# A change to a kernel

A Trainium2 kernel in raw Bass. Each change is traced through the code before it is run; then its result is given, and at the end why.

## The inputs

From the reference program:

~~~python
D_MODEL = 2048
BATCH = 1
SEQ = 256
DEPTH = 2
CHUNK = 64
Q_BLOCK = 128
N_MEM = 256
MAX_OFFSET = 4096
H_A = 4
DK_A = 64
DV_A = 2 * DK_A
H_B = 6
D_B = 128
FORGET_BIAS_CENTRE = 2.0
H_C = 6
Q_LORA = 512
KV_LORA = 256
D_NOPE = 64
D_ROPE = 32
DV_C = 128
ROPE_THETA = 10000.0
D_MIX = H_A * DV_A + H_B * D_B + H_C * DV_C
SPLIT_SIZES = (H_A * 2 * DK_A, H_A * 2 * DK_A, H_A * DV_A,
               H_B * D_B, H_B * D_B, H_B * D_B, H_B,
               Q_LORA, KV_LORA, D_ROPE)
D_IN = 2 * H_A * 2 * DK_A + H_A * DV_A + 3 * H_B * D_B + H_B + Q_LORA + KV_LORA + D_ROPE
N_BUCKETS = 32
MAX_DISTANCE = 512
H_X = 4
D_X = 128
D_FF = 4096
CONV_W = 3
EPS = 1e-6
NEG_INF = -1e30
kernel_name = "hymba_style_diff_fox_mla_streaming_trunk"
_drawn_inputs = setup_inputs
def setup_inputs(seed: int = 0) -> dict:
    key = jax.random.key(seed)
    ks = jax.random.split(key, 22)
    f32 = jnp.float32
    def nrm(k, shape, scale):
        return jax.random.normal(k, shape, f32) * scale
    def gain(k, shape):
        return 1.0 + 0.05 * jax.random.normal(k, shape, f32)
    x = nrm(ks[0], (BATCH, SEQ, D_MODEL), 1.0)
    mem = nrm(ks[1], (BATCH, N_MEM, D_MODEL), 1.0)
    offset = jax.random.randint(ks[2], (BATCH, 1), 0, MAX_OFFSET, dtype=jnp.int32)
    positions = offset + jnp.arange(SEQ, dtype=jnp.int32)[None, :]
    rel_bias = nrm(ks[3], (N_BUCKETS, H_A), 0.5)
    w_in = nrm(ks[4], (DEPTH, D_MODEL, D_IN), D_MODEL ** -0.5)
    b_forget = FORGET_BIAS_CENTRE + 0.5 * jax.random.normal(ks[5], (DEPTH, H_B), f32)
    lam = nrm(ks[6], (DEPTH, 4, DK_A), 0.1)
    q_norm = gain(ks[7], (DEPTH, Q_LORA))
    kv_norm = gain(ks[8], (DEPTH, KV_LORA))
    w_uq = nrm(ks[9], (DEPTH, Q_LORA, H_C * (D_NOPE + D_ROPE)), Q_LORA ** -0.5)
    w_ukv = nrm(ks[10], (DEPTH, KV_LORA, H_C * (D_NOPE + DV_C)), KV_LORA ** -0.5)
    head_norm = gain(ks[11], (DEPTH, D_MIX))
    w_out = nrm(ks[12], (DEPTH, D_MIX, D_MODEL), D_MIX ** -0.5)
    norm_gains = gain(ks[13], (DEPTH, 6, D_MODEL))
    mem_norm = gain(ks[14], (DEPTH, D_MODEL))
    wq_x = nrm(ks[15], (DEPTH, D_MODEL, H_X * D_X), D_MODEL ** -0.5)
    wkv_x = nrm(ks[16], (DEPTH, D_MODEL, 2 * H_X * D_X), D_MODEL ** -0.5)
    wo_x = nrm(ks[17], (DEPTH, H_X * D_X, D_MODEL), (H_X * D_X) ** -0.5)
    w_up = nrm(ks[18], (DEPTH, D_MODEL, 2 * D_FF), D_MODEL ** -0.5)
    conv_w = nrm(ks[19], (DEPTH, CONV_W, 2 * D_FF), CONV_W ** -0.5)
    conv_b = nrm(ks[20], (DEPTH, 2 * D_FF), 0.02)
    w_down = nrm(ks[21], (DEPTH, D_FF, D_MODEL), D_FF ** -0.5)
    return {"x": x, "mem": mem, "positions": positions, "rel_bias": rel_bias,
            "w_in": w_in, "b_forget": b_forget, "lam": lam, "q_norm": q_norm,
            "kv_norm": kv_norm, "w_uq": w_uq, "w_ukv": w_ukv, "head_norm": head_norm,
            "w_out": w_out, "norm_gains": norm_gains, "mem_norm": mem_norm,
            "wq_x": wq_x, "wkv_x": wkv_x, "wo_x": wo_x, "w_up": w_up,
            "conv_w": conv_w, "conv_b": conv_b, "w_down": w_down}
def setup_inputs(seed=0):
    import zlib
    import numpy as np
    out = dict(_drawn_inputs(seed))
    spreads = {}
    factors = {'conv_b': 2.82}
    for name, (base, spread) in spreads.items():
        noise = np.random.default_rng([zlib.crc32(name.encode()), seed]).standard_normal(out[name].shape)
        drawn = base * np.exp(spread * noise) if base else spread * noise
        out[name] = jnp.asarray(drawn.astype(out[name].dtype))
    for name, factor in factors.items():
        out[name] = (out[name] * factor).astype(out[name].dtype)
    return out
~~~

## The kernel

This version passes the check below. Parts that the changes do not touch are left out, as marked.

~~~python
from contextlib import ExitStack
import numpy as np
import concourse.bass as bass
from concourse import mybir
F32 = mybir.dt.float32
F32R = mybir.dt.float32r
BF16 = mybir.dt.bfloat16
I32 = mybir.dt.int32
ALU = mybir.AluOpType
ACT = mybir.ActivationFunctionType
AX = mybir.AxisListType.X
P = 128
D, SEQ, DEPTH = 2048, 256, 2
TB = SEQ // P
KC = D // P
H_A, DK_A, H_B, D_B, H_C = 4, 64, 6, 128, 6
# ... lines 17 to 20 left out
HEADS = H_A + H_B + H_C
# ... lines 22 to 27 left out
W_IN_GROUPS = [
# ... lines 29 to 37 left out
N_IN = sum(g[2] for g in W_IN_GROUPS)
P_OUT = N_IN
P_MEMK = P_OUT + 32
P_WQ = P_MEMK + 8
# ... lines 42 to 44 left out
UPG = 16
# ... lines 46 to 64 left out
C_FSGN = C_H1 + DEPTH * KC
C_FSUB, C_FLO, C_FA, C_FONE, C_FNEG, C_FPOS = [C_FSGN + 1 + i for i in range(5)] + [C_FSGN + 6 + H_B]
NCONST = C_FPOS + H_B
# ... lines 68 to 70 left out
HEAD_SEQ = [("C", h) for h in range(H_C)] + [("B", h) for h in range(H_B)] + [("A", h) for h in range(H_A)]
# ... lines 72 to 77 left out
BATCHES = {H_A + H_B: (HEADS, H_C - 1), H_A: (H_A + H_B, H_C + H_B - 1), 0: (H_A, HEADS - 1)}
# ... lines 79 to 113 left out
def layer_steps(layer):
    after = {}
    def at(p, *steps):
        after.setdefault(p, []).extend(steps)
    ends = {}
    p = 0
    for gi, (name, _, n, _, _) in enumerate(W_IN_GROUPS):
        p += n
        ends[name] = p - 1
        at((10 if layer else 12) if name == "cq" else p - 1, ("evac", gi))
    if layer == 0:
        at(4, ("params",))
        at(5, ("tables",))
        at(7, ("x_stats", 0, 0))
# ... lines 128 to 134 stand in the diff
            at(p + 3, ("bias", i))
        for i, p in enumerate((7, 12, 14, 19)):
            at(p, ("trig", i))
    at(12 if layer else 14, ("latent", "squares_q"))
    for i, part in ((0, "squares"), (2 if layer else 3, "rstd"), (4 if layer else 5, "scale"), (5, "rope_k")):
# ... lines 140 to 142 left out
    for i, part in enumerate(("abs", "exp", "one", "ln", "log_f")):
# ... lines 144 to 171 left out
    at(o_at[-1], ("osq", HEADS - 1), ("load_gain", 0), ("onorm", 0))
    at(98, ("head_T", 6), ("head_T", 7))
    at(99, ("load_mem",))
    at(P_OUT + 13, ("evac", G_OUT))
    at(P_OUT + 15, ("evac", G_OUT + 1))
    for i in range(8):
        at(P_OUT + 18 + i, ("mem_T", i))
    if layer == 0:
        at(P_OUT + 2, ("load_mem_rows",))
# ... lines 181 to 187 stand in the diff
    at(P_MEMK + 7, ("evac", G_MEMK + 1))
    for i in range(8):
        at(P_MEMK + i // 2, ("upd", 0, i))
        at(P_MEMK + 3 + i // 2, ("h2", i))
# ... lines 192 to 198 stand in the diff
        at(P_MEMV + (0 if h < 2 else 1), ("XS", h))
        at(P_MEMV + 1 + h, ("XN", h))
        at(P_MEMV + 3 + h, ("XT", h))
# ... lines 202 to 206 left out
    for p in range(P_UP - 2):
        if layer > 0 and p < 8:
            continue
        if layer > 0 and p == 8:
            steps += LAYER_TURN
        steps.append(("mm", p))
        steps.extend(sorted(after.get(p, []), key=lambda s: s[0] != "evac"))
# ... lines 214 to 230 left out
    _, kind, _, ch, w = W_IN_GROUPS[gi]
# ... lines 232 to 236 left out
    for layer in range(DEPTH):
# ... lines 238 to 248 left out
GROUP = {g[0]: i for i, g in enumerate(W_IN_GROUPS)}
# ... lines 250 to 269 left out
        self.eng, self.sem, self.n = eng, sem, 0
    def done(self, ins):
        ins.then_inc(self.sem, 1)
        self.n += 1
        self.eng.wait_ge(self.sem, self.n)
def build(nc, stream, x_in, x_t_in, mem_in, mem_t_in, pos_in, consts_in, cols_in, rows_in, lam_in, gains_in, out):
    with ExitStack() as ctx:
        def sem(name):
            return ctx.enter_context(nc.semaphore(name))
        base = (nc.sbuf_base + 31) // 32 * 32
        K = 1024
        def sb(name, shape, off, dt=F32):
            n = int(np.prod(shape[1:])) * (2 if dt == BF16 else 4)
            assert base + off + n <= nc.sbuf_usable_end, (name, off, n)
            return nc.alloc_sbuf_tensor_at(name, shape, dt, offset=base + off)
# ... lines 285 to 291 left out
        BIG = 112 * K
        qa_t = sb("qa_t", [P, 4, SEQ], BIG)
        ka_t = sb("ka_t", [P, 4, SEQ], BIG + 4 * K)
        qb_t = sb("qb_t", [P, 6, SEQ], BIG + 8 * K)
        kb_t = sb("kb_t", [P, 6, SEQ], BIG + 14 * K)
# ... lines 297 to 302 left out
        o_t = sb("o_t", [P, HEADS, 2, SEQ], BIG, F32R)
# ... lines 304 to 306 left out
        k_cat = sb("k_cat", [P, TB, H_C, DQ_C], BIG + 12 * K + 768)
        rope_a = sb("rope_a", [P, TB, H_C, HR], BIG + 17 * K + 512)
        rope_b = sb("rope_b", [P, TB, H_C, HR], BIG + 18 * K + 256)
        rope_c = sb("rope_c", [P, TB, H_C, HR], BIG + 19 * K)
# ... lines 311 to 318 stand in the diff
        past_edge = sb("past_edge", [P, SEQ], BIG + 24 * K)
        dtab = sb("dtab", [P, 3, H_A], BIG + 25 * K)
        dpart = sb("dpart", [P, 3, H_A], BIG + 25 * K + 64, BF16)
# ... lines 322 to 335 left out
        act_t = sb("act_t", [P, 2 * KC, 2, SEQ], BIG, F32R)
        gain_f = sb("gain_f", [P, D], 176 * K)
        y_f = sb("y_f", [P, 8, TB, 256], 96 * K)
# ... lines 339 to 346 stand in the diff
        rm_t = sb("rm_t", [P, SEQ], SCR + 12 * K)
        junk_o = sb("junk_o", [P, TB, P], SCR + 15 * K)
        up_lo = sb("up_lo", [P, 4, SEQ], SCR)
        up_u = sb("up_u", [P, 4, SEQ], SCR + 4 * K)
        up_c = sb("up_c", [P, 4, SEQ], SCR + 8 * K)
        up_g = sb("up_g", [P, 2, SEQ], SCR + 12 * K)
        up_a = sb("up_a", [P, 2, SEQ], SCR + 14 * K)
# ... lines 354 to 359 left out
        mask_b = small("mask_b", [P, 384])
        mask_c = small("mask_c", [P, 384])
        ident = small("ident", [P, P])
        r_t = small("r_t", [P, SEQ])
        cols = small("cols", [P, NCOL])
        rows = small("rows", [P, NROW])
        consts = small("consts", [P, NCONST])
# ... lines 367 to 378 left out
        rst_x = small("rst_x", [P, TB])
        rst_m = small("rst_m", [P, TB])
# ... lines 381 to 394 left out
        z_f = small("z_f", [P, TB, H_B])
        e_f = small("e_f", [P, TB, H_B])
        z_w = small("z_w", [P, TB, 4, 32])
# ... lines 398 to 417 left out
        rstx_ready = sem("rstx_ready")
        rstm_ready = sem("rstm_ready")
# ... lines 420 to 458 left out
        f_abs = sem("f_abs")
        f_exp = sem("f_exp")
# ... lines 461 to 467 stand in the diff
        osq_ready = sem("osq_ready")
        on_ready = sem("on_ready")
        xm_ready = sem("xm_ready")
        xpn_ready = sem("xpn_ready")
        up_free = [sem(f"up_free{i}") for i in range(2)]
# ... lines 473 to 491 left out
        def acc_read(l, g):
            return acc_free[acc_slot(l, g)], (l * NGROUPS + g) // 2 + 2
        def item_read(l, item):
            w = ITEM[(l, item)]
            return bank_free[w % 4], w // 4 + 2
        def item_done(l, item):
            return bank_done, ITEM[(l, item)] + 1
# ... lines 499 to 516 left out
        def tsplit_job(item, layer):
            kind, i = item
            two = [2 * i, 2 * i + 1]
            if kind in ("h1", "h1_0", "h1_1"):
                at = C_H1 + layer * KC
                return h_t, two, [consts[:, at + c:at + c + 1] for c in two]
            if kind == "h2":
# ... lines 524 to 529 left out
                heads = HEAD_ORDER[2 * i:2 * i + 2]
                return o_t, heads, [cols[:, CHEAD + h:CHEAD + h + 1] for h in heads]
            if kind == "latent_T":
# ... lines 533 to 538 stand in the diff
        def _(sp):
            sp.dma_start(raw[:, 0, :], stream[0]).then_inc(landed[0], 16)
            sp.dma_start(x_t[:, 0:2, :], x_t_in[:, 0:2, :]).then_inc(x_t_here[0], 16)
# ... lines 542 to 577 left out
        def _(pe):
            pe.sem_inc(split_free, SPL)
# ... lines 580 to 592 left out
            for l in range(DEPTH):
# ... lines 594 to 604 left out
                def nat_mm(g, slot, c0, src, chunks, width, first, last, col=0, woff=0, tbs=range(TB)):
                    hi = w_hi[:, slot, woff:woff + len(chunks) * width].rearrange("p (c n) -> p c n", n=width)
                    lo = w_lo[:, slot, woff:woff + len(chunks) * width].rearrange("p (c n) -> p c n", n=width)
                    for j, c in enumerate(chunks):
                        f, e = first and j == 0, last and j == len(chunks) - 1
                        for tb in tbs:
                            dst = acc(l, g, tb)[:, col:col + width]
# ... lines 612 to 629 left out
                def tile_ready(item):
                    pe.wait_ge(*item_read(l, item))
# ... lines 632 to 663 left out
                                tile_ready(("h1", j))
# ... lines 665 to 713 left out
                def piece(p):
# ... lines 715 to 723 left out
                    elif p < P_MEMV:
                        k, j = (p - P_MEMK) // 4, (p - P_MEMK) % 4
                        src, tiles = (m_t, "mem_T") if k < 2 else (h2_t, "h2")
# ... lines 727 to 754 left out
                    else:
                        j = p - P_UP
                        if j == 0:
                            pe.wait_ge(*acc_read(l, G_WO + 2))
                            pe.wait_ge(up_free[0], l * (UPG // 2) + 1)
# ... lines 760 to 783 left out
                def x_tile(step):
# ... lines 785 to 789 left out
                    else:
                        pe.wait_ge(*x_block(l, {"h2": 0, "h3": 1}[kind], i))
                    x_transposes(take_bank(step), i)
                for step in LAYER_STEPS[l]:
# ... lines 794 to 831 left out
                    elif kind == "bias":
# ... lines 833 to 836 left out
                        for part in range(3):
                            for s in range(4):
                                mm = pe.matmul(b[32 * s:32 * s + 32, :], tab_bd[:, part, :], ind[:, i % 2, 512 * s:512 * s + 512],
# ... lines 840 to 853 stand in the diff
                        h = step[1]
                        pe.wait_ge(*acc_read(l, G_MEMK + h // 2))
                        pe.wait_ge(*acc_read(l, G_WQ + h // 2))
# ... lines 857 to 870 left out
                    elif kind == "XO":
# ... lines 872 to 874 left out
                        for h in range(H_X):
                            pe.wait_ge(*item_read(l, ("XT", h)))
# ... lines 877 to 879 left out
                        pe.wait_ge(*acc_read(l, G_MEMV))
# ... lines 881 to 884 left out
                    elif kind == "latent_T":
                        pe.wait_ge(c_scaled, l + 1)
                        b = take_bank(step)
                        for kk, c in enumerate(LATENT_CHUNKS[step[1]]):
                            src = cq[:, :, c * P:(c + 1) * P] if c < 4 else ckv[:, :, (c - 4) * P:(c - 3) * P]
# ... lines 890 to 892 left out
                    elif kind == "latent_qk_T":
# ... lines 894 to 896 left out
                        for a, src in enumerate((q_nat, k_cat)):
                            for tb in range(TB):
                                mm = pe.transpose(b[0:DQ_C, a * SEQ + tb * P:a * SEQ + (tb + 1) * P], src[:, tb, h, :], ident[:])
                        mm.then_inc(bank_done, 1)
                    elif kind == "forget_scan":
                        pe.wait_ge(lf_ready, l + 1)
                        b = take_bank(step)
                        for tb in range(TB):
                            mm = pe.transpose(b[:, tb * P:(tb + 1) * P], z_w[:, tb].rearrange("p g h -> p (g h)"), ident[:])
                        mm.then_inc(bank_done, 1)
                    elif kind == "S":
                        hk, h = HEAD_SEQ[step[1]]
                        if hk == "A":
                            pe.wait_ge(*acc_read(l, GROUP[f"qa{h // 2}"]))
                            pe.wait_ge(*acc_read(l, GROUP[f"ka{h // 2}"]))
# ... lines 912 to 918 stand in the diff
                            b = take_bank(("S", job))
                            m = job[1]
                            for tb, (o, nk) in enumerate(((0, P), (P, SEQ))):
                                dst, q = b[:, o:o + nk], slice(tb * P, (tb + 1) * P)
                                if hk == "A":
# ... lines 924 to 931 stand in the diff
                    elif kind == "T":
                        n = step[1]
                        slot = score_tile_slot(n)
# ... lines 935 to 939 left out
                        for t, o in enumerate((0, P, 2 * P)):
                            mm = pe.transpose(b[:, t * P:(t + 1) * P], s_sb[:, slot, o:o + P], ident[:])
                        mm.then_inc(bank_done, 1)
                    elif kind == "O":
                        n = step[1]
                        hk, h = HEAD_SEQ[n]
                        v = {"A": va, "B": vb, "C": vc}[hk]
                        for name in {"A": ["va"], "B": ["vb", "vbf"], "C": ["ukv0", "ukv1", "ukv2"]}[hk]:
                            pe.wait_ge(*acc_read(l, GROUP[name]))
                        pe.wait_ge(*item_read(l, ("T", n)))
# ... lines 950 to 968 left out
                for b in range(4):
                    if b != r_bank:
                        pe.wait_ge(*item_read(*LAST_ITEMS[(l, b)]))
                pe.wait_ge(up_free[1], l * (UPG // 2) + 1)
                for j in range(8):
                    up_piece(1, j, P_UP + 8 + j, last_bank=r_bank if j == 0 else None)
                pe.sem_inc(gate, 1)
                with pe.Fori(0, UPG // 2 - 1) as i:
                    for half in (0, 1):
                        pe.wait_ge(up_free[half], l * (UPG // 2) + i + 2)
                        for j in range(8):
                            up_piece(half, j, i * 16 + (P_UP + 16 + 8 * half + j))
                pe.wait_ge(up_free[0], l * (UPG // 2) + UPG // 2 + 1)
                for k in range(4):
                    g = G_DOWN + k
                    take_acc(g)
                    for j in range(16 if k < 3 else 14 if l < DEPTH - 1 else LAST_BY_TILE):
                        take_piece(P_DOWN + 16 * k + j)
                        if k == 0:
                            pe.wait_ge(act_ready, l * UPG + j + 1)
                        nat_mm(g, j % SPL, 0, act_t, [2 * j, 2 * j + 1], 512, j == 0, j == 15).then_inc(split_free, 1)
                pe.wait_ge(up_free[1], l * (UPG // 2) + UPG // 2 + 1)
# ... lines 991 to 995 left out
        def _(act):
            def split_hi(slot, rslot, landed_count, piece_count, width=PW):
                act.wait_ge(landed[rslot], landed_count)
                act.wait_ge(split_free, piece_count)
                act.activation(w_hi[:, slot, 0:width], raw[:, rslot, 0:width], ACT.Copy).then_inc(hi_ready, 1)
            act.dma_start(consts[:], consts_in).then_inc(first_here, 16)
# ... lines 1002 to 1013 left out
            def x_t_chunk(c):
                act.wait_ge(x_t_here[c // 2 if c < 4 else c // 4 + 1], 16)
                act.activation(h_t[:, c, 0, :], x_t[:, c, :], ACT.Copy, scale=tsplit_job(("h1", c // 2), 0)[2][c % 2]).then_inc(x_t_hi, 1)
            for p in range(SPL):
# ... lines 1018 to 1022 left out
                act.activation(w_hi[:, p, 0:512], raw[:, p, 0:512], ACT.Copy).then_inc(half_hi, 1)
                if p < 2:
                    x_t_chunk(2 * p)
                act.activation(w_hi[:, p, 512:1024], raw[:, p, 512:1024], ACT.Copy).then_inc(hi_ready, 1)
# ... lines 1027 to 1032 left out
            for l in range(DEPTH):
# ... lines 1034 to 1040 left out
                def read_bank(item):
                    act.wait_ge(*item_done(l, item))
                    return bank(l, item)
                def free_bank(ins, item):
                    ins.then_inc(bank_free[ITEM[(l, item)] % 4], 1)
# ... lines 1046 to 1103 left out
                for step in LAYER_STEPS[l]:
# ... lines 1105 to 1118 left out
                    elif kind == "evac":
# ... lines 1120 to 1126 left out
                        if gi == G_MEMV:
                            act.wait_ge(rstm_ready, 1)
                            act.wait_ge(memv_first, l + 1)
                            act.activation(vx[:, 0, :], acc(l, gi, 0), ACT.Copy, scale=rst_m[:, 0:1]).then_inc(vx_first, 1)
                            group_done(gi)
                            act.activation(vx[:, 1, :], acc(l, gi, 1), ACT.Copy, scale=rst_m[:, 1:2]).then_inc(acc_free[acc_slot(l, gi)], 1)
# ... lines 1133 to 1142 left out
                        if scaled:
                            act.wait_ge(rstx_ready, l * 3 + 1)
# ... lines 1145 to 1170 left out
                    elif kind == "bias":
                        i = step[1]
                        b = read_bank(step)
                        dst = bias_raw0[:, i, :] if i < 2 else bias_raw1[:, i - 2, :]
                        act.activation(dst, b, ACT.Copy).then_inc(bias_out, 1)
                        act.wait_ge(bias_out, i + 1)
                        act.sem_inc(bank_free[ITEM[(l, step)] % 4], 1)
                    elif kind == "y_scale":
                        tb = step[1]
                        act.wait_ge(root_ready, 2 * l + tb + 1)
                        for i in POOLED:
                            act.activation(y_a[:, i, tb, :], y_a[:, i, tb, :], ACT.Copy, scale=rst[:, tb:tb + 1]).then_inc(y_scaled, 1)
# ... lines 1183 to 1185 left out
                    elif step == ("latent", "squares_q"):
                        act.wait_ge(*acc_read(l, GROUP["cq"]))
# ... lines 1188 to 1191 left out
                    elif step == ("latent", "squares"):
                        act.wait_ge(*acc_read(l, GROUP["ckv"]))
# ... lines 1194 to 1197 left out
                    elif step == ("latent", "scale"):
                        act.wait_ge(rst_ready, l + 1)
                        for tb in range(TB):
                            act.activation(cq[:, tb, :], cq[:, tb, :], ACT.Copy, scale=rst[:, tb:tb + 1])
                        for tb in range(TB):
                            ins = act.activation(ckv[:, tb, 0:256], ckv[:, tb, 0:256], ACT.Copy, scale=rst[:, 2 + tb:3 + tb])
# ... lines 1204 to 1207 left out
                        x_stats(*step[1:])
                    elif kind == "lam":
                        act.wait_ge(lam_prod_ready, l + 1)
# ... lines 1211 to 1217 stand in the diff
                        col = {"A": 0, "B": H_A, "C": H_A + H_B}[hk] + h
                        act.wait_ge(*item_read(l, ("O", n)))
                        if n > 0:
                            act.wait_ge(osq_ready, l * HEADS + n)
# ... lines 1222 to 1225 left out
                    elif kind == "root_table":
                        act.activation(lamv[:, 5:6], ident[:, 0:1], ACT.Sqrt)
                    elif kind == "load_gain":
                        if step[1] == 0:
                            act.wait_ge(*item_done(l, ("O", HEADS - 1)))
                        else:
                            act.wait_ge(*acc_read(l, G_OUT + 3))
                        act.dma_start(gain_a[:], gains_in[l * 3 + step[1]].partition_broadcast(P)).then_inc(gain_here, 16)
                    elif kind == "load_mem":
                        act.wait_ge(*item_done(l, ("head_T", 7)))
                        act.dma_start(m_x[:], mem_t_in).then_inc(mem_x_here, 16)
                    elif kind == "load_mem_rows":
                        act.wait_ge(*pieces_used(l, P_OUT))
                        act.dma_start(m_nat[:], mem_in.rearrange("(t p) d -> p t d", p=P)).then_inc(mem_here, 16)
                    elif kind == "mem_T":
                        i = step[1]
                        act.wait_ge(*pieces_used(l, P_OUT))
                        act.wait_ge(mem_sq, 2)
                        act.wait_ge(mem_x_here, l * 16 + 16)
                        dst, chunks, gains = tsplit_job(step, l)
# ... lines 1246 to 1274 left out
                    elif step == ("forget", "exp"):
                        act.wait_ge(f_abs, l + 1)
                        act.activation(e_f[:], e_f[:], ACT.Exp, scale=-1.0).then_inc(f_exp, 1)
                    elif step == ("forget", "ln"):
                        act.wait_ge(f_one, l + 1)
                        act.activation(e_f[:], e_f[:], ACT.Ln).then_inc(f_ln, 1)
# ... lines 1281 to 1288 left out
                    elif kind == "T":
                        n = step[1]
                        b = read_bank(step)
                        if n >= 1:
                            act.wait_ge(*item_done(l, ("O", n - 1)))
# ... lines 1294 to 1296 left out
                def up_tail(i, half, j):
                    g = i * 2 + half
                    if j == 0:
                        act.wait_ge(*pieces_used(l, i * 16 + (P_UP + 8 * half + 8)))
                        act.wait_ge(up_free[1 - half], l * (UPG // 2) + i + (1 + half))
                        act.activation(up_lo[:], ps[:, 4 * half:4 * half + 4, SEQ:2 * SEQ], ACT.Copy).then_inc(up_lo_ready, 1)
                    if j == 3:
                        act.wait_ge(up_conv_ready, l * UPG + g + 1)
                        act.activation(up_g[:], up_c[:, 0:2, :], ACT.Gelu_apprx_tanh).then_inc(up_gelu_ready, 1)
                    if j == 5:
                        act.wait_ge(up_mul_ready, l * UPG + g + 2)
                        act.activation(act_t[:, bass.ds(2 * g, 2), 0, :], up_a[:], ACT.Copy).then_inc(up_hi_ready, 1)
# ... lines 1309 to 1335 left out
        def _(dve):
# ... lines 1337 to 1347 left out
            def lo_tile(dst, chunks, gains, b):
                for kk, c in enumerate(chunks):
                    src, hi = b[:, kk * SEQ:(kk + 1) * SEQ], dst[:, c, 0, :].bitcast(F32)
# ... lines 1351 to 1363 left out
                dve.scalar_tensor_tensor(h_t[:, c, 1, :], x_t[:, c, :], tsplit_job(("h1", c // 2), 0)[2][c % 2],
                                         h_t[:, c, 0, :].bitcast(F32), ALU.mult, ALU.subtract).then_inc(x_t_done, 1)
# ... lines 1366 to 1440 left out
            for l in range(DEPTH):
# ... lines 1442 to 1446 left out
                def read_bank(item):
                    dve.wait_ge(*item_done(l, item))
                    return bank(l, item)
                def free_bank(ins, item):
                    ins.then_inc(bank_free[ITEM[(l, item)] % 4], 1)
# ... lines 1452 to 1457 left out
                def t_evac(g, dst, factors):
                    dve.wait_ge(t_lo_ready, l * len(T_GROUPS) + T_GROUPS.index(g) + 1)
                    st.done(dve.tensor_tensor(dst, ps[:, 2 * acc_slot(l, g):2 * acc_slot(l, g) + 2, 0:SEQ], t_lo[:], ALU.add))
                    dve.tensor_tensor(dst, dst, factors[:].unsqueeze(1).to_broadcast([P, 2, SEQ]), ALU.mult).then_inc(
                        acc_free[acc_slot(l, g)], 1)
                def y_gain(g, yk, yt, gt):
# ... lines 1464 to 1476 left out
                    dve.sem_inc(acc_free[acc_slot(l, g)], 1)
# ... lines 1478 to 1480 left out
                def y_part(layer, k):
                    dve.wait_ge(*last_square(layer, k, -1))
# ... lines 1483 to 1485 left out
                    dve.sem_inc(ypart_ready, 1)
                def y_root(layer, k, tb):
                    c = slice(tb, tb + 1)
                    dve.wait_ge(*last_square(layer, k, tb))
                    dve.tensor_scalar(nvar[:, c], ysq[:, tb, 3:4], -0.5 / D, ypart[:, tb, 2:3], ALU.mult, ALU.add)
                    dve.wait_ge(ydev_ready, layer * 4 + (2 * k + tb - 1))
# ... lines 1492 to 1494 left out
                def x_part(k):
# ... lines 1496 to 1498 left out
                    dve.sem_inc(xpart_ready, 1)
                def x_root(k):
# ... lines 1501 to 1510 left out
                    dve.sem_inc(rstx_ready, 1)
                def y_last(layer, k, tb):
                    yt, gt = (y_a, gain_a) if k == 1 else (y_f, gain_f)
                    dve.wait_ge(*last_square(layer, k, tb))
                    st.done(dve.tensor_tensor(yt[:, 6:8, tb, :], acc(layer, last_group(k), tb).rearrange("p (b n) -> p b n", n=256),
                                              gt[:, 1536:2048].rearrange("p (b n) -> p b n", n=256), ALU.mult))
                def upd_tile(k, tb, i):
# ... lines 1518 to 1521 left out
                    if k == 1 and i == 0:
                        dve.sem_inc(root_ready, 1)
# ... lines 1524 to 1529 left out
                for step in LAYER_STEPS[l]:
# ... lines 1531 to 1546 left out
                    elif kind == "y_last":
                        k, tb = step[1:]
                        y_last(l if k == 1 else l - 1, k, tb)
                        if tb == 1:
                            dve.sem_inc(acc_free[acc_slot(l if k == 1 else l - 1, last_group(k))], 1)
                    elif kind == "upd_tile":
                        upd_tile(*step[1:])
                    elif kind == "evac":
                        gi = step[1]
                        if gi >= G_OUT:
                            if gi < G_MEMK:
# ... lines 1558 to 1569 stand in the diff
                                y_gain(gi, 4 + gi - G_WO, y_a, gain_a)
                            continue
# ... lines 1572 to 1578 stand in the diff
                        i = step[1]
                        tb, blk, rows_of, keys = BIAS_ROUNDS[i]
                        if i >= 2:
                            dve.wait_ge(*item_done(l, ("bias", i - 2)))
# ... lines 1583 to 1585 left out
                        at = posg[:, tb, :, rows_of * blk:rows_of * blk + rows_of].unsqueeze(3).to_broadcast(shape)
                        key = past_edge[:, 0:keys].unsqueeze(1).unsqueeze(1).to_broadcast(shape)
# ... lines 1588 to 1595 left out
                    elif step == ("trig", 2):
                        turn_rest(1, 0.0)
                        dve.sem_inc(setup_dve, 1)
                    elif step == ("latent", "rstd"):
                        dve.wait_ge(lat_sq, l + 1)
                        rsqrt(rst[:, 0:4], 0, 4, [(ssq[:, 0:2], Q_LORA, 2), (ssq[:, 2:4], KV_LORA, 2)])
                        dve.sem_inc(rst_ready, 1)
                    elif step == ("latent", "rope_k"):
                        dve.wait_ge(*acc_read(l, GROUP["ckv"]))
# ... lines 1605 to 1619 left out
                    elif kind == "x_rstd":
# ... lines 1621 to 1623 left out
                        dve.sem_inc(rstx_ready, 1)
# ... lines 1625 to 1628 left out
                    elif kind == "mem_rstd":
                        dve.wait_ge(mem_sq, 2)
                        rsqrt(rst_m[:], 8, 8 + TB, [(ssq[:, 0:TB], D, TB)])
                        dve.sem_inc(rstm_ready, 1)
                    elif kind == "y_rstd":
                        y_rstd()
                    elif kind == "upd" and step[1] == 1 and step[2] in POOLED:
                        dve.wait_ge(*x_block(l, 1, step[2] - 1))
                        dve.wait_ge(*x_pooled(l, step[2]))
                        dve.sem_inc(x_ready, 1)
                    elif kind == "upd":
                        x_update(y_f if step[1] == 2 else y_a, step[2])
                    elif kind == "lam":
                        if l > 0:
                            dve.wait_ge(*item_read(l, ("h1", 7)))
# ... lines 1644 to 1656 left out
                    elif kind == "XN":
                        h = step[1]
                        dve.wait_ge(*item_read(l, ("XS", h)))
# ... lines 1660 to 1663 left out
                    elif kind == "rope_q":
                        dve.wait_ge(*acc_read(l, GROUP["uq0"]))
                        dve.wait_ge(*acc_read(l, GROUP["uq1"]))
# ... lines 1667 to 1677 left out
                    elif kind == "k_cat":
                        dve.wait_ge(*acc_read(l, GROUP["ukv2"]))
                        for tb in range(TB):
                            ins = dve.tensor_copy(k_cat[:, tb, :, D_NOPE:], kr[:, tb:tb + 1, :].to_broadcast([P, H_C, D_ROPE]))
                        ins.then_inc(k_cat_ready, 1)
                    elif step == ("forget", "abs"):
                        dve.wait_ge(*acc_read(l, GROUP["vbf"]))
                        bf = rows[:, RBF:RBF + H_B].unsqueeze(1).to_broadcast([P, TB, H_B])
                        st.done(dve.tensor_tensor(z_f[:], z_f[:], bf, ALU.add))
                        dve.scalar_tensor_tensor(e_f[:], z_f[:], -1.0, z_f[:], ALU.mult, ALU.max).then_inc(f_abs, 1)
                    elif step == ("forget", "one"):
                        dve.wait_ge(f_exp, l + 1)
                        dve.tensor_scalar(e_f[:], e_f[:], 1.0, None, ALU.add).then_inc(f_one, 1)
                        st.done(dve.tensor_scalar(z_f[:], z_f[:], 0.0, None, ALU.min))
                    elif step == ("forget", "log_f"):
# ... lines 1693 to 1717 stand in the diff
                        scale = {"A": DK_A, "B": D_B, "C": DQ_C}[hk] ** -0.5
                        if hk == "A":
                            dve.wait_ge(bias_done, 1)
                        else:
                            dve.wait_ge(setup_pool, 2)
# ... lines 1723 to 1733 stand in the diff
                            dve.tensor_reduce(nmax[:, j % 4, 0:1], s[:, 0:P], AX, ALU.max, negate=True)
                            dve.tensor_reduce(nmax[:, j % 4, 1:2], s[:, P:384], AX, ALU.max, negate=True).then_inc(s_ready, 1)
                    elif kind == "N":
                        n = step[1]
                        hk, h = HEAD_SEQ[n]
                        jl = JOB[jobs_of(n)[-1]]
                        dve.wait_ge(p_ready, l * len(JOB) + jl + 1)
                        if hk == "A":
# ... lines 1742 to 1754 left out
                    elif kind == "O":
                        n = step[1]
                        hk, h = HEAD_SEQ[n]
# ... lines 1758 to 1761 left out
                    elif kind == "onorm":
                        h0 = step[1]
                        h1, n = BATCHES[h0]
                        nh = h1 - h0
                        dve.wait_ge(osq_ready, l * HEADS + n + 1)
# ... lines 1767 to 1778 left out
                dve.wait_ge(*item_read(l, ("R", "h3")))
                dve.sem_inc(gate, 1)
                def up_split(i, half, j):
                    split_dyn(P_UP + 8 * half + SPL, j, i, 16)
                def up_tail(i, half, j):
                    g = i * 2 + half
                    if j == 0:
                        dve.wait_ge(up_lo_ready, l * UPG + g + 1)
                        dve.tensor_tensor(up_u[:], ps[:, 4 * half:4 * half + 4, 0:SEQ], up_lo[:], ALU.add).then_inc(up_sum, 1)
                        dve.wait_ge(up_sum, l * UPG + g + 1)
                        dve.tensor_tensor(up_u[:], up_u[:], r_t[:].unsqueeze(1).to_broadcast([P, 4, SEQ]), ALU.mult).then_inc(
                            up_free[half], 1)
                    if j == 2:
                        dve.wait_ge(up_aff_ready, l * UPG + g + 1)
# ... lines 1793 to 1796 left out
                        dve.wait_ge(up_tap, l * UPG + g + 1)
# ... lines 1798 to 1801 left out
                    if j == 4:
                        dve.wait_ge(up_gelu_ready, l * UPG + g + 1)
                        dve.tensor_tensor(up_a[:], up_g[:], up_c[:, 2:4, :], ALU.mult).then_inc(up_mul_ready, 1)
                    if j == 6:
                        dve.wait_ge(up_hi_ready, l * UPG + g + 1)
                        dve.tensor_tensor(act_t[:, bass.ds(2 * g, 2), 1, :], up_a[:],
                                          act_t[:, bass.ds(2 * g, 2), 0, :].bitcast(F32), ALU.subtract).then_inc(act_ready, 1)
# ... lines 1809 to 1838 left out
        def _(pool):
            pool.memset(z_w[:], 0.0).then_inc(zeros_ready, 1)
# ... lines 1841 to 1853 left out
            pool.sem_inc(setup_pool, 1)
# ... lines 1855 to 1868 left out
            pool.wait_ge(pool_step, 7)
            pool.sem_inc(bias_done, 1)
# ... lines 1871 to 1876 stand in the diff
                        c = slice(256 * i, 256 * i + 256)
                        ins = pool.tensor_tensor(x[:, tb, c], y_a[:, i, tb, :], x[:, tb, c], ALU.add)
                        if tb == 1:
                            ins.then_inc(x_pool, 1)
                with pool.Fori(0, UPG // 2) as i:
                    for half in range(2):
                        g = i * 2 + half
                        pool.wait_ge(up_mul_ready, l * UPG + g + 1)
                        pool.tensor_copy(cw[:], cols[:, bass.ds(g * 16 + CCONV, 16)]).then_inc(cw_ready, 1)
                        pool.wait_ge(cw_ready, l * UPG + g + 1)
                        pool.wait_ge(up_free[half], l * (UPG // 2) + i + 2)
                        pool.sem_inc(gate, 1)
# ... lines 1889 to 1913 left out
        for name, kind, _, chunks, _ in W_IN_GROUPS:
# ... lines 1915 to 1940 left out
def kernel(**inputs):
# ... lines 1942 to 1947 left out
    consts = np.zeros((P, NCONST), np.float32)
# ... lines 1949 to 1978 left out
        consts[rows_g, C_EDGE] = edge
# ... lines 1980 to 2006 left out
~~~

## The check

Each version is built for the chip and then run in the instruction-level simulator with its race detector on. The run must end, and the outputs must be finite and agree with the reference within bounds. A version can fail by a data race, a semaphore race, a deadlock, NaN or inf, wrong values, a read of memory that it has not written, or a refusal by the build. The simulator fills memory that was never written with NaN and refuses most reads of bytes that still belong to an earlier tile.

## Change 1, to the kernel above

~~~diff
--- before.py
+++ after.py
@@ -128,7 +128,6 @@
         at(9, ("x_stats", 0, 1))
         at(11, ("x_rstd", 0))
     at(8 if layer else 26, ("lam",))
-    at(11 if layer else 14, ("R", "h1"))
     if layer == 0:
         for i, p in enumerate((24, 26, 28, 30, 32, 34)):
             at(p, ("ind", i))
@@ -181,7 +180,6 @@
         at(P_OUT + 16, ("mem_stats", 0))
         at(P_OUT + 17, ("mem_stats", 1))
         at(P_OUT + 20, ("mem_rstd",))
-    at(P_OUT + 22, ("R", "mem"))
     at(P_OUT + 23, ("evac", G_OUT + 2))
     at(P_OUT + 31, ("evac", G_OUT + 3), ("y_rstd", 0))
     at(P_MEMK + 3, ("evac", G_MEMK))
@@ -192,7 +190,6 @@
     at(P_MEMK + 2, ("load_gain", 1), ("x_stats", 1, 0))
     at(P_MEMK + 4, ("x_stats", 1, 1))
     at(P_MEMK + 6, ("x_rstd", 1))
-    at(P_WQ + 1, ("R", "h2"))
     at(P_WQ + 3, ("evac", G_WQ))
     at(P_WQ + 7, ("evac", G_WQ + 1))
     for h in range(H_X):
@@ -311,8 +308,6 @@
         c_t = sb("c_t", [P, 6, 2, SEQ], BIG + 48 * K, F32R)
         lf_ones = sb("lf_ones", [P, SEQ], BIG + 15 * K)
         f_row = sb("f_row", [P, SEQ], BIG + 16 * K)
-        f_hi = sb("f_hi", [P, SEQ], BIG + 26 * K, F32R)
-        f_part = sb("f_part", [P, SEQ], BIG + 27 * K)
         pos_i = sb("pos_i", [P, SEQ + TB + 2 * 32], BIG + 21 * K, I32)
         pos = sb("pos", [P, SEQ + TB + 2 * 32], BIG + 22 * K + 512)
         posk, posg = pos[:, 0:SEQ], pos[:, SEQ + TB:].rearrange("p (t s r) -> p t s r", t=TB, r=8)
@@ -339,8 +334,8 @@
         SCR = 176 * K
         s_sb = sb("s_sb", [P, 3, 384], SCR)
         p_t = sb("p_t", [P, 384], SCR + 4 * K + 512)
-        fa = sb("fa", [P, SEQ], SCR + 6 * K, F32R)
-        fb = sb("fb", [P, H_B, SEQ], SCR + 7 * K, F32R)
+        f_q = sb("f_q", [P, H_B, TB], SCR + 6 * K)
+        f_k = sb("f_k", [P, H_B, SEQ], SCR + 7 * K)
         t_lo = sb("t_lo", [P, 2, SEQ], SCR + 13 * K)
         gain_a = sb("gain_a", [P, D], SCR)
         junk = sb("junk", [P, D], SCR + 8 * K, BF16)
@@ -461,7 +456,12 @@
         f_one = sem("f_one")
         f_ln = sem("f_ln")
         lf_ready = sem("lf_ready")
-        fab_ready = sem("fab_ready")
+        f_summed = sem("f_summed")
+        f_put = sem("f_put")
+        f_got = sem("f_got")
+        r_put = sem("r_put")
+        r_got = sem("r_got")
+        rm_got = sem("rm_got")
         s_ready = sem("s_ready")
         p_ready = sem("p_ready")
         pn_ready = sem("pn_ready")
@@ -533,6 +533,8 @@
                 return c_t, LATENT_CHUNKS[i], [cols[:, CQN + c:CQN + c + 1] for c in LATENT_CHUNKS[i]]
             return xo_t, [i], None
         bias_hbm0 = nc.dram_tensor("bias_hbm0", (4 * H_A, 4, 8 * P), F32, kind="Internal").ap()
+        f_hbm = nc.dram_tensor("f_hbm", (DEPTH, H_B, SEQ), F32, kind="Internal").ap()
+        r_hbm = nc.dram_tensor("r_hbm", (2 * DEPTH + 1, SEQ), F32, kind="Internal").ap()
         bias_hbm1 = nc.dram_tensor("bias_hbm1", (4 * H_A, 4, 8 * SEQ), F32, kind="Internal").ap()
         block = ctx.enter_context(nc.Block())
         @block.sync
@@ -840,14 +842,10 @@
                                                start=(part == 0), stop=(part == 2), skip_group_check=True)
                         mm.then_inc(bank_done, 1)
                     elif kind == "R":
-                        if step[1] == "mem":
-                            pe.wait_ge(rstm_ready, 1)
-                        else:
-                            pe.wait_ge(rstx_ready, l * 3 + int(step[1][1]))
-                        src = rst_m if step[1] == "mem" else rst_x
+                        pe.wait_ge(rstx_ready, l * 3 + 3)
                         b = take_bank(step)
                         for tb in range(TB):
-                            mm = pe.matmul(b[:, tb * P:(tb + 1) * P], src[:, tb:tb + 1].to_broadcast([P, P]), ident[:],
+                            mm = pe.matmul(b[:, tb * P:(tb + 1) * P], rst_x[:, tb:tb + 1].to_broadcast([P, P]), ident[:],
                                            start=True, stop=True)
                         mm.then_inc(bank_done, 1)
                     elif kind == "XS":
@@ -912,7 +910,6 @@
                         elif hk == "B":
                             pe.wait_ge(*acc_read(l, GROUP[f"qb{h // 2}"]))
                             pe.wait_ge(*acc_read(l, GROUP[f"kb{h // 2}"]))
-                            pe.wait_ge(fab_ready, l + 1)
                         else:
                             pe.wait_ge(*item_read(l, ("latent_qk_T", h)))
                         for job in jobs_of(step[1]):
@@ -924,8 +921,7 @@
                                     r = slice(m * DK_A, (m + 1) * DK_A)
                                     mm = pe.matmul(dst, qa_t[r, h, q], ka_t[r, h, 0:nk], start=True, stop=True)
                                 elif hk == "B":
-                                    pe.matmul(dst, qb_t[:, h, q], kb_t[:, h, 0:nk], start=True, stop=False)
-                                    mm = pe.matmul(dst, fa[:, q], fb[:, h, 0:nk], start=False, stop=True)
+                                    mm = pe.matmul(dst, qb_t[:, h, q], kb_t[:, h, 0:nk], start=True, stop=True)
                                 else:
                                     mm = pe.matmul(dst, qc_t[0:DQ_C, h, q], kc_t[0:DQ_C, h, 0:nk], start=True, stop=True)
                             mm.then_inc(bank_done, 1)
@@ -1211,7 +1207,7 @@
                         act.activation(lamv[:, 2:4], lamv[:, 0:2], ACT.Exp).then_inc(lam_exp_ready, 1)
                     elif kind == "R":
                         b = read_bank(step)
-                        free_bank(act.activation((rm_t if step[1] == "mem" else r_t)[:], b[:, 0:SEQ], ACT.Copy), step)
+                        free_bank(act.activation(r_t[:], b[:, 0:SEQ], ACT.Copy), step)
                     elif kind == "osq":
                         n = step[1]
                         hk, h = HEAD_SEQ[n]
@@ -1558,12 +1554,12 @@
                                 y_gain(gi, gi - G_OUT, y_a, gain_a)
                             elif gi < G_WQ:
                                 if gi == G_MEMK:
-                                    dve.wait_ge(*item_read(l, ("R", "mem")))
+                                    dve.wait_ge(rm_got, 16 * (l + 1))
                                 k = gi - G_MEMK
                                 t_evac(gi, kx_t[:, 2 * k:2 * k + 2, :], rm_t)
                             elif gi < G_MEMV:
                                 if gi == G_WQ:
-                                    dve.wait_ge(*item_read(l, ("R", "h2")))
+                                    dve.wait_ge(r_got, 16 * (2 * l + 2))
                                 k = gi - G_WQ
                                 t_evac(gi, qx_t[:, 2 * k:2 * k + 2, :], r_t)
                             elif gi >= G_WO:
@@ -1572,7 +1568,7 @@
                         name = W_IN_GROUPS[gi][0]
                         if W_IN_GROUPS[gi][1] == "T":
                             if name == "qb0":
-                                dve.wait_ge(*item_read(l, ("R", "h1")))
+                                dve.wait_ge(r_got, 16 * (2 * l + 1))
                             t, i = {"qa": qa_t, "ka": ka_t, "qb": qb_t, "kb": kb_t}[name[:2]], int(name[2])
                             t_evac(gi, t[:, 2 * i:2 * i + 2, :], r_t)
                     elif kind == "ind":
@@ -1693,25 +1689,15 @@
                         dve.wait_ge(f_ln, l + 1)
                         wide = [P, 4, H_B]
                         for tb in range(TB):
-                            ins = dve.tensor_tensor(z_w[:, tb, :, 0:H_B], z_f[:, tb:tb + 1, :].to_broadcast(wide),
-                                                    e_f[:, tb:tb + 1, :].to_broadcast(wide), ALU.subtract)
+                            ins = dve.tensor_tensor(z_w[:, tb, :, 0:H_B], e_f[:, tb:tb + 1, :].to_broadcast(wide),
+                                                    z_f[:, tb:tb + 1, :].to_broadcast(wide), ALU.subtract)
                         ins.then_inc(lf_ready, 1)
                     elif kind == "forget_scan":
                         b = read_bank(step)
                         st.done(dve.memset(lf_ones[:], 1.0))
-                        ins = dve.tensor_tensor_scan(f_row[:], lf_ones[:], b[:, 0:SEQ], 0.0, ALU.mult, ALU.add)
-                        free_bank(ins, step)
+                        free_bank(dve.tensor_tensor_scan(f_row[:], lf_ones[:], b[:, 0:SEQ], 0.0, ALU.mult, ALU.add), step)
                         dve.wait_ge(*item_read(l, step))
-                        fc = [consts[:, c:c + 1] for c in (C_FSGN, C_FSUB, C_FLO, C_FA, C_FONE)]
-                        st.done(dve.tensor_scalar(f_row[:], f_row[:], fc[0], None, ALU.mult))
-                        st.done(dve.tensor_copy(f_hi[:], f_row[:]))
-                        st.done(dve.tensor_scalar(f_part[:], f_hi[:].bitcast(F32), fc[1], None, ALU.mult))
-                        st.done(dve.scalar_tensor_tensor(f_part[:], f_row[:], fc[2], f_part[:], ALU.mult, ALU.add))
-                        dve.tensor_scalar(fa[:], f_part[:], fc[3], fc[4], ALU.mult, ALU.add)
-                        for h in range(H_B):
-                            ins = dve.tensor_scalar(fb[:, h, :], f_part[:], consts[:, C_FNEG + h:C_FNEG + h + 1],
-                                                    consts[:, C_FPOS + h:C_FPOS + h + 1], ALU.mult, ALU.add)
-                        ins.then_inc(fab_ready, 1)
+                        dve.sem_inc(f_summed, 1)
                     elif kind == "S":
                         n = step[1]
                         hk, h = HEAD_SEQ[n]
@@ -1723,11 +1709,18 @@
                         tile = bias[:, h, :] if hk == "A" else (mask_b if hk == "B" else mask_c)[:]
                         for job in jobs_of(n):
                             j = JOB[job]
-                            b = read_bank(("S", job))
                             if j >= 3:
                                 prev = next(m for (m, mm_) in JOB if JOB[(m, mm_)] == j - 3)
                                 dve.wait_ge(*item_done(l, ("T", prev)))
                             s = s_sb[:, j % 3, :]
+                            if hk == "B":
+                                dve.wait_ge(f_got, 32 * (l + 1))
+                                for tb, (o, nk) in enumerate(((0, P), (P, SEQ))):
+                                    ins = dve.scalar_tensor_tensor(s[:, o:o + nk], f_k[:, h, 0:nk], f_q[:, h, tb:tb + 1],
+                                                                   mask_b[:, o:o + nk], ALU.subtract, ALU.add)
+                                st.done(ins)
+                                tile = s
+                            b = read_bank(("S", job))
                             ins = dve.scalar_tensor_tensor(s, b[:, 0:384], float(scale), tile, ALU.mult, ALU.add)
                             free_bank(ins, ("S", job))
                             dve.wait_ge(*item_read(l, ("S", job)))
@@ -1871,6 +1864,30 @@
             for l in range(DEPTH):
                 pool.wait_ge(par_here, l * 48 + 48)
                 pool.sem_inc(gate, 1)
+                def factor_row(n, src, dst, here):
+                    pool.dma_start(r_hbm[n].rearrange("(t p) -> p t", p=P), src[:]).then_inc(r_put, 16)
+                    pool.wait_ge(r_put, 16 * (n + 1))
+                    pool.dma_start(dst[:], r_hbm[n].partition_broadcast(P)).then_inc(here, 16)
+                pool.wait_ge(rstx_ready, l * 3 + 1)
+                if l > 0:
+                    pool.wait_ge(up_free[0], l * (UPG // 2) + 1)
+                    pool.wait_ge(up_free[1], l * (UPG // 2) + 1)
+                factor_row(3 * l, rst_x, r_t, r_got)
+                pool.wait_ge(f_summed, l + 1)
+                pool.dma_start(f_hbm[l], f_row[0:H_B, :]).then_inc(f_put, 16)
+                pool.wait_ge(f_put, 16 * (l + 1))
+                pool.dma_start(f_k[:].rearrange("p h s -> p (h s)"),
+                               f_hbm[l].rearrange("h s -> (h s)").partition_broadcast(P)).then_inc(f_got, 16)
+                pool.dma_start(f_q[:], f_hbm[l].rearrange("h (t p) -> p h t", p=P)).then_inc(f_got, 16)
+                if l == 0:
+                    pool.wait_ge(rstm_ready, 1)
+                    factor_row(1, rst_m, rm_t, rm_got)
+                else:
+                    pool.wait_ge(*item_done(l, ("O", HEADS - 1)))
+                    pool.dma_start(rm_t[:], r_hbm[1].partition_broadcast(P)).then_inc(rm_got, 16)
+                pool.wait_ge(rstx_ready, l * 3 + 2)
+                pool.wait_ge(*acc_read(l, GROUP["ka1"]))
+                factor_row(3 * l + 2 if l == 0 else 4, rst_x, r_t, r_got)
                 for tb in range(TB):
                     for i in POOLED:
                         pool.wait_ge(y_scaled, 4 * l + 2 * tb + i - 2)
~~~

### Trace

1. Hunks in order.
- Three `("R", …)` steps go (h1, mem, h2); the h3 one stays.
- `f_hi`, `f_part`, `fa`, `fb` go. `f_q` appears at SCR+6K and `f_k` at SCR+7K.
- `fab_ready` goes; `f_summed`, `f_put`, `f_got`, `r_put`, `r_got`, `rm_got` appear.
- DRAM tensors `f_hbm` (2,6,256) and `r_hbm` (5,256) appear.
- PE: `R` always waits `rstx_ready` for l*3+3. The B scores lose the second matmul and the fab wait.
- ACT: `R` writes only `r_t`.
- DVE: three `item_read` waits become `rm_got` and `r_got` waits. The sign of `z_w` flips, `forget_scan` stops at `f_row`, and the B scores add `f_k - f_q + mask_b`.
- Pool: DMA round trips fill `r_t`, `rm_t`, `f_k` and `f_q`.

2. Do the semaphore counts agree? `factor_row` uses n=0, 1, 2 in layer 0 and 3, 4 in layer 1, so the `r_put` waits are 16, 32, 48, 64, 80 in issue order, and index 4 is the last of 5 rows. `r_got` reaches 16, 32, 48, 64; DVE waits 16*(2l+1) and 16*(2l+2), the same four values. `rm_got` reaches 16 and 32. `f_got` gains 32 per layer and is waited at 32 and 64, full totals of both DMAs. No intermediate count is used, as the Trainium skill's page "DMA: Bandwidth & Descriptors" requires. The counts hold.

3. Is `rst_x` overwritten while a DMA reads it? The first read is finished before Pool passes `r_put` and issues the broadcast. DVE waits `r_got` at `qb0` and only later computes the h2 factor. It waits the second `r_got` at `G_WQ` before the h3 factor. Both reads are ordered.

4. Is `r_t` written too early? In layer 1 Pool waits `up_free[0]` and `up_free[1]` at 9, increments attached to the DVE multiply that reads `r_t`. For h2 it waits `acc_read(l, GROUP["ka1"])`, again released by the multiply. Whether `ka1` is the last T group depends on `W_IN_GROUPS`, which is left out. ACT's later h3 write follows DVE's `r_got` wait through `rstx_ready` and PE.

5. Scratch space: `f_k` is 6*256*4 = 6 KiB, SCR+7K to SCR+13K; `rm_t` is SCR+12K to SCR+13K, the bytes of `f_k` head 5. In layer 0 Pool writes `rm_t` after `rstm_ready`, which DVE raises at P_OUT+20, after its head-5 read that `st.done` waits out. In layer 1 it waits for the last `O`, which follows all scores. `f_q` takes 48 bytes at SCR+6K, exactly past `p_t` (4.5K to 6K). `gain_a` is reloaded only after the last `O`. These reuses close.

6. Arithmetic: `e_f - z_f` is minus log f, so the scan gives G = -cumsum. The bias wanted is F_q - F_k = G_k - G_q, and the code takes `f_k`, subtracts the scalar `f_q[:, h, tb]` and adds the mask. The scale multiplies only the bank. The view `"h (t p) -> p h t"` maps q = tb*128+p. Rows 0 to 5 of the transposed `z_w` are the heads of group 0. The values are right.

7. DVE B score: two writes into `s`, `st.done` on the second, then an in-place op with `tile = s`. The wait sits between producer and consumer and the DVE queue is strict FIFO. The scalar is a [P,1] SBUF operand and all operands start at partition 0, so the form is legal. The earlier reader of the slot is closed by `item_done(l, ("T", prev))`, kept ahead of the write. It holds.

8. Can Pool deadlock? Its layer code follows `pool.wait_ge(pool_step, 7)` and `pool.sem_inc(bias_done, 1)`. `bias_done` is what DVE needs before the A scores, so the bias tables appear to be finished there, which needs `("ind", 5)` at step 34 on DVE. DVE now waits `r_got` at the `qb0` evac. If that evac stood before step 34, DVE would wait on Pool and Pool on DVE. The place of `qb0` in `W_IN_GROUPS` and Pool lines 1855 to 1868 are left out. `k_cat` (BIG+12.75K to 17.25K) shares bytes with the last part of `qb_t` and with `kb_t`, which points to those groups coming after the latent work, so probably late enough. The danger stays open but is less likely.

9. What now reads `f_row`? Formerly DVE alone consumed it, in its own order. Now `pool.dma_start(f_hbm[l], f_row[0:H_B, :])` reads it after `f_summed`. `f_row` is BIG+16K to BIG+17K. `kb_t` starts at BIG+14K with 1 KiB per head, so head 2 is exactly BIG+16K to BIG+17K. That head is written by the `kb1` evac, `t_evac` on DVE into `kb_t[:, 2:4, :]`.

10. Must the `kb1` evac follow the scan? Yes: otherwise the scan would overwrite `kb_t` head 2 before its scores are taken, and those bytes must survive to B head 2's `S`. So DVE's order is scan, `f_summed`, then at some point the write of `kb1`.

11. Does anything hold that write until the DMA has read `f_row`? `f_put` is waited only by Pool. `f_got` is waited by DVE only inside a B score. The evac itself waits `t_lo_ready` from ACT, which follows PE and the weight pieces. `r_got` at `qb0` comes from a DMA issued before Pool even waits `f_summed`, so it says nothing about `f_row`. The wait PE once made on `fab_ready` is gone and concerned other bytes. The only possible cover is a B score placed in DVE's order before the `kb1` evac. Six C heads come first in `HEAD_SEQ`, but that alone does not place the B scores after `kb1`. The step list that would settle it is left out.

12. If they do come after it, DVE writes partitions 0 to 127 of BIG+16K while a Pool-issued DMA may still be reading partitions 0 to 5. Then, even if simulated timing leaves the data intact, no semaphore orders the pair, and a race detector reports that. `lf_ones` is read only by DVE's own scan, which DVE waits out with `item_read(l, step)`, so `kb0` does no harm.

13. Remaining places: the bank rotation after dropping the R items follows `ITEM`, taken from the step list. DRAM rows are read only after the matching put wait. `r_hbm[1]` in layer 1 was put in layer 0, before its wait for 32.

14. Weighing: the `f_row` read against the `kb1` write is the strongest danger, resting on printed addresses and on a wait not found; only an early B score would close it. The Pool and DVE cycle through `bias_done` ranks second. If neither bites, the version should pass, with the new `f_row` DMA as the riskiest access, closed then by `dve.wait_ge(f_got, 32 * (l + 1))`. The forecast is a data race.

Verdict before the run: it fails with a data race (chance of passing: 36 in 100).

### Result

The version was refused by the build.

~~~text
ValueError: Your last dimension for r_hbm ap.ap=[[1, 128], [128, 2]] isn't contiguous! This results in O(n) DMAs for 1 element each. Fix or silence with `dma_start(..., allow_slow_non_contiguous=True)` or `with nc.allow_non_contiguous_dma(reason=...)`, which add [1, 1] padding
  line 2021, in kernel: build(nc, *args, out)
  line 1831, in build: @block.gpsimd
  line 1875, in _: factor_row(3 * l, rst_x, r_t, r_got)
  line 1868, in factor_row: pool.dma_start(r_hbm[n].rearrange("(t p) -> p t", p=P), src[:]).then_inc(r_put, 16)
~~~

## Trying a fix

The build refuses the first `factor_row` call: `r_hbm[n].rearrange("(t p) -> p t", p=P)` gives `[[1, 128], [128, 2]]`, whose last dimension steps 128 elements. The change's round trip set it off. The `f_q` load, `"h (t p) -> p h t"`, repeats the slip. The put needs layout `(p t)`, last step 1; then `t_evac`, the printed reader of both fetched factor rows, must read `2*q + t`. A strided fetch would only move the fault. `f_q` is constant along each query's keys, and the row maximum in `nmax` cancels it, so `f_k` plus mask suffices. Trace steps 9 to 12 also leave `f_row` under `kb_t` head 2; `k_cat` covers those bytes too. The old `fa` space at SCR+6K, held through the B scores before the change, is free without `f_q`.

~~~diff
--- before.py
+++ after.py
@@ -308,5 +308,4 @@
         c_t = sb("c_t", [P, 6, 2, SEQ], BIG + 48 * K, F32R)
         lf_ones = sb("lf_ones", [P, SEQ], BIG + 15 * K)
-        f_row = sb("f_row", [P, SEQ], BIG + 16 * K)
         pos_i = sb("pos_i", [P, SEQ + TB + 2 * 32], BIG + 21 * K, I32)
         pos = sb("pos", [P, SEQ + TB + 2 * 32], BIG + 22 * K + 512)
@@ -335,5 +334,5 @@
         s_sb = sb("s_sb", [P, 3, 384], SCR)
         p_t = sb("p_t", [P, 384], SCR + 4 * K + 512)
-        f_q = sb("f_q", [P, H_B, TB], SCR + 6 * K)
+        f_row = sb("f_row", [P, SEQ], SCR + 6 * K)
         f_k = sb("f_k", [P, H_B, SEQ], SCR + 7 * K)
         t_lo = sb("t_lo", [P, 2, SEQ], SCR + 13 * K)
@@ -1455,5 +1454,7 @@
                     dve.wait_ge(t_lo_ready, l * len(T_GROUPS) + T_GROUPS.index(g) + 1)
                     st.done(dve.tensor_tensor(dst, ps[:, 2 * acc_slot(l, g):2 * acc_slot(l, g) + 2, 0:SEQ], t_lo[:], ALU.add))
-                    dve.tensor_tensor(dst, dst, factors[:].unsqueeze(1).to_broadcast([P, 2, SEQ]), ALU.mult).then_inc(
+                    halves = dst.rearrange("p c (t q) -> p c t q", t=TB)
+                    factor = factors[:].rearrange("p (q t) -> p t q", t=TB).unsqueeze(1).to_broadcast([P, 2, TB, P])
+                    dve.tensor_tensor(halves, halves, factor, ALU.mult).then_inc(
                         acc_free[acc_slot(l, g)], 1)
                 def y_gain(g, yk, yt, gt):
@@ -1715,8 +1716,7 @@
                             s = s_sb[:, j % 3, :]
                             if hk == "B":
-                                dve.wait_ge(f_got, 32 * (l + 1))
+                                dve.wait_ge(f_got, 16 * (l + 1))
                                 for tb, (o, nk) in enumerate(((0, P), (P, SEQ))):
-                                    ins = dve.scalar_tensor_tensor(s[:, o:o + nk], f_k[:, h, 0:nk], f_q[:, h, tb:tb + 1],
-                                                                   mask_b[:, o:o + nk], ALU.subtract, ALU.add)
+                                    ins = dve.tensor_tensor(s[:, o:o + nk], f_k[:, h, 0:nk], mask_b[:, o:o + nk], ALU.add)
                                 st.done(ins)
                                 tile = s
@@ -1866,5 +1866,5 @@
                 pool.sem_inc(gate, 1)
                 def factor_row(n, src, dst, here):
-                    pool.dma_start(r_hbm[n].rearrange("(t p) -> p t", p=P), src[:]).then_inc(r_put, 16)
+                    pool.dma_start(r_hbm[n].rearrange("(p t) -> p t", t=TB), src[:]).then_inc(r_put, 16)
                     pool.wait_ge(r_put, 16 * (n + 1))
                     pool.dma_start(dst[:], r_hbm[n].partition_broadcast(P)).then_inc(here, 16)
@@ -1879,5 +1879,4 @@
                 pool.dma_start(f_k[:].rearrange("p h s -> p (h s)"),
                                f_hbm[l].rearrange("h s -> (h s)").partition_broadcast(P)).then_inc(f_got, 16)
-                pool.dma_start(f_q[:], f_hbm[l].rearrange("h (t p) -> p h t", p=P)).then_inc(f_got, 16)
                 if l == 0:
                     pool.wait_ge(rstm_ready, 1)
~~~

Every DRAM view of the new round trips now ends in step 1. One DMA per layer raises `f_got`, so the waits are 16 and 32. `f_row` fills SCR+6K to SCR+7K, between `p_t` and `f_k`, and the `f_got` wait also orders its read. The new risks are the permuted multiply with three free dimensions and a left-out reader of `r_t` in token order. The possible Pool and DVE cycle through `bias_done` stays. A pass is somewhat more likely than not. Chance of passing: 62 in 100.

The patched version passed the check.

The pass confirms that the patched access patterns build and give accepted values; the patched version was not run on a chip. It cures the refusal without adding a wait, and gives up the `f_q` term. That the row maximum cancels this term rests on left-out lines that read `nmax`. Moving `f_row` frees the shared bytes, but no run tested it alone, so a race there is not proven. No other refused view remains in the printed lines.

## Why change 1 failed

The rule is the builder's, stated by its message: in a raw Bass kernel like this one, a DMA whose last dimension is not contiguous is refused unless that is explicitly allowed. The Trainium skill's page "DMA: Bandwidth & Descriptors" gives the cost behind it, one descriptor per element.

Before the change nothing here could break the rule. The row factors were broadcast by a PE matmul, and the forget term reached the B scores through the matmul of `fa` and `fb`, so neither passed through DRAM.

On a chip. The build refuses this version, so no program exists and nothing reaches a chip.

The trace in hindsight. Step 2 is where `factor_row` was taken up, and it counted only rows and increments; step 3 asked only when its source is read. Neither wrote out the access pattern of the put. Step 6 did quote the sister view `"h (t p) -> p h t"`, but checked only that q = tb*128+p, as if a correct index map were also an accepted DMA. The steps and counts follow from the printed shape `(2 * DEPTH + 1, SEQ)`.

Steps 9 to 12 suspected a second fault, `f_row` against head 2 of `kb_t`. Their addresses recount correctly, but no run tested whether there is a race: the build stopped first, and the patched version has `f_row` at `SCR + 6 * K`, outside `kb_t`. Step 14 therefore ranked an untested suspicion first and left out the build rule, so its sentence that the version should pass if neither danger bites is false.

To carry over. When a change adds a DMA, above all one with a rearranged DRAM view, write out its [step, count] pairs and check that the last step is 1, or that the call or a surrounding `with` explicitly allows a non-contiguous last dimension.
